# A change to a kernel

A Trainium2 kernel in Tile. Each change is traced through the code before it is run; then its result is given, and at the end why.

## The inputs

From the reference program:

~~~python
D_MODEL = 1024
BATCH = 1
SEQ = 256
DEPTH = 1
ATT_Q_HEADS = 8
ATT_KV_HEADS = 2
ATT_HEAD_DIM = 64
WINDOW = 128
ATT_BLOCK = 128
GLA_HEADS = 4
GLA_DK = 64
GLA_DV = 128
GLA_GATE_RANK = 16
GLA_GATE_NORMALIZER = 16.0
GLA_CHUNK = 64
N_EXPERTS = 32
TOP_K = 4
D_EXPERT = 1024
SWIGLU_LIMIT = 7.0
SWIGLU_ALPHA = 1.702
MOE_BLOCK = 128
NORM_EPS = 1e-6
ATT_WIDTH = ATT_Q_HEADS * ATT_HEAD_DIM
ATT_KV_WIDTH = ATT_KV_HEADS * ATT_HEAD_DIM
GLA_K_WIDTH = GLA_HEADS * GLA_DK
GLA_V_WIDTH = GLA_HEADS * GLA_DV
MIX_WIDTH = ATT_WIDTH + GLA_V_WIDTH
IN_SPLITS = (ATT_WIDTH, ATT_KV_WIDTH, ATT_KV_WIDTH, GLA_K_WIDTH, GLA_K_WIDTH, GLA_V_WIDTH, GLA_V_WIDTH, GLA_GATE_RANK)
IN_WIDTH = 2 * ATT_WIDTH + 2 * ATT_KV_WIDTH + 2 * GLA_K_WIDTH + 2 * GLA_V_WIDTH + GLA_GATE_RANK - ATT_WIDTH
D_FF = 2816
A_HEADS = 8
A_HEAD_DIM = 64
A_WIDTH = A_HEADS * A_HEAD_DIM
MOBA_BLOCK = 256
MOBA_TOPK = 3
Q_CHUNK = 64
G_GROUPS = 8
G_CHUNK = 128
G_WIDTH = 512
G_GROUP_DIM = G_WIDTH // G_GROUPS
def setup_inputs(seed=0):
    out = dict(first_inputs(seed))
    for name, value in second_inputs(seed + 1).items():
        if name != "x":
            out[name + "_2"] = value
    return out
def setup_inputs(seed=0):
    import zlib
    import numpy as np
    out = dict(_drawn_inputs(seed))
    spreads = {}
    factors = {'g_post_mix': 4.626,
     'g_post_ffn': 8.0,
     'g_gla_norm': 2.715,
     'sinks': 4.359,
     'b_router': 3.606,
     'b_mlp1': 7.807,
     'b_mlp2': 8.0,
     'ffn1_norm_2': 2.792,
     'mix_norm_2': 2.812,
     'gmlp_ln_g_2': 8.0,
     'gmlp_ln_b_2': 45.82,
     'gmlp_b_s_2': 3.798,
     'b_gate_2': 8.0,
     'ffn2_norm_2': 3.149}
    for name, (base, spread) in spreads.items():
        noise = np.random.default_rng([zlib.crc32(name.encode()), seed]).standard_normal(out[name].shape)
        drawn = base * np.exp(spread * noise) if base else spread * noise
        out[name] = __import__('jax').numpy.asarray(drawn.astype(out[name].dtype))
    for name, factor in factors.items():
        out[name] = (out[name] * factor).astype(out[name].dtype)
    return out
~~~

## The kernel

This version passes the check below. Parts that the changes do not touch are left out, as marked.

~~~python
from contextlib import ExitStack
import numpy as np
import concourse.bass as bass
import concourse.tile as tile
from concourse import mybir
from concourse.bass import ds
from concourse._compat import with_exitstack
F32 = mybir.dt.float32
F32R = mybir.dt.float32r
BF16 = mybir.dt.bfloat16
I32 = mybir.dt.int32
U32 = mybir.dt.uint32
# ... lines 13 to 16 left out
T = 256
D = 1024
KD = D // 128
NE = 32
CAP = 64
MORE = 32
# ... lines 23 to 26 left out
GB = 2
NA = 4
N0 = 3
NB = 2
NC = 3
ND = 5
IN2 = (8, 0, 9, 1, 6, 2, 7, 3, 4, 5)
NORM_AT = 5
AHEAD = 2
@with_exitstack
def body(ctx: ExitStack, tc: tile.TileContext, I, out, dbg=None, n_experts=NE):
    nc = tc.nc
    dbg = dbg or {}
    def dump(name, ap):
        if name in dbg:
            nc.gpsimd.dma_start(dbg[name], ap)
    const = ctx.enter_context(tc.tile_pool(name="const", bufs=1))
    xpool = ctx.enter_context(tc.tile_pool(name="xres", bufs=1))
    ring = ctx.enter_context(tc.tile_pool(name="ring", bufs=1))
    rst = ctx.enter_context(ExitStack())
    mconst = rst.enter_context(tc.tile_pool(name="mconst", bufs=1))
    b13 = mconst.tile([128, 2 * D], BF16, name="b13")
    oh3 = mconst.tile([128, NE], BF16, name="oh3")
    b2 = mconst.tile([32, D], F32, name="b2")
    S1 = ctx.enter_context(ExitStack())
    Y = S1.enter_context(tc.tile_pool(name="proj", bufs=1))
    S2 = ctx.enter_context(ExitStack())
    E = S2.enter_context(tc.tile_pool(name="early", bufs=1))
# ... lines 55 to 66 stand in the diff
    slot_of = {}
    tiles = {}
    where = {}
    def add(key, *parts):
        where[key] = len(chunks)
        chunks.append(parts)
    def load_more():
        while state["loaded"] < len(chunks) and slots:
            i = state["loaded"]
            s = slots.pop(0)
            if i >= s[2]:
                continue
            t = s[0].tile([128, 2048], F32, name="chunk", tag=s[1], bufs=1)
            tiles[i] = t
            slot_of[i] = s
            for view, src in chunks[i]:
                nc.sync.dma_start(view(t), src)
            state["loaded"] += 1
    def raw(key):
        return tiles[where[key]]
    def done(key):
        slots.append(slot_of[where[key]])
        load_more()
    def more_slots(stack, name, n, limit, side="left"):
        pool = stack.enter_context(tc.tile_pool(name=name, bufs=1, side=side))
# ... lines 92 to 114 left out
    for j, n in ((2, 1), (4, 2), (3, 2), (5, 2), (6, 2), (7, 2), (8, 2), (None, 3)):
        if j is not None:
            add_in(j)
        for _ in range(n):
            add_ada(*mods.pop(0))
# ... lines 120 to 127 left out
    for e in range(n_experts):
        for k in range(KD):
            add(("m1", e, k), (flat(2048), I["w_mlp1"][0, e, k * 128:(k + 1) * 128, :]))
        for k in range(4):
            add(("m2", e, k), (cols(2, 1024), I["w_mlp2"][0, e, k * 256:(k + 1) * 256, :]
                               .rearrange("(f p) d -> p f d", p=128)))
    state["moe_end"] = len(chunks)
    def add_ffn(n):
        g, u, d = (I[f"ffn{n}_w_{s}_2"][0] for s in ("gate", "up", "down"))
# ... lines 137 to 158 left out
    slots.append((Y, "chunkp", state["in_end"]))
# ... lines 160 to 170 left out
    def bcast(name, n, src, pool=const):
        t = pool.tile([128, n], F32, name=name)
        nc.scalar.dma_start(t, bass.AP(tensor=src.tensor, offset=src.offset, ap=[[0, 128], [1, n]]))
        return t
    sink_b = bcast("sink_b", 8, I["sinks"])
    rout_b = bcast("rout_b", NE, I["b_router"])
# ... lines 177 to 185 left out
    w_rt = const.tile([128, KD, NE], F32, name="w_rt")
# ... lines 187 to 203 left out
    fold = const.tile([128, NE], F32, name="fold")
# ... lines 205 to 232 left out
    slot1 = iota("slot1", CAP, 1)
    iota_e = iota("iota_e", NE, 0)
    tokid = const.tile([128, 2], F32, name="tokid")
    nc.gpsimd.iota(tokid, pattern=[[128, 2]], base=0, channel_multiplier=1, allow_small_or_imprecise_dtypes=True)
    def transpose(dst, src):
        nc.tensor.transpose(dst, src, ident)
    def split(pool, src, shape, name, tag, bufs, hi_view=None):
        hi = pool.tile(shape, F32R, name=name + "h", tag=tag + "h", bufs=bufs)
        lo = pool.tile(shape, F32R, name=name + "l", tag=tag + "l", bufs=bufs)
        nc.scalar.activation(hi, src, AF.Copy)
        nc.vector.tensor_tensor(lo, src, hi.bitcast(F32), op=OP.subtract)
        return hi, lo
    def mm3(ps, wl, xl, nk, first=True, k0=0):
        (wh, wo), (xh, xo) = wl, xl
        for k in range(nk):
            for a, b in ((wh(k), xh[:, k0 + k, :]), (wh(k), xo[:, k0 + k, :]), (wo(k), xh[:, k0 + k, :])):
                nc.tensor.matmul(ps, a, b, start=first, stop=False, skip_group_check=True)
# ... lines 250 to 261 left out
    class Rstd:
# ... lines 263 to 265 left out
        def add(self, c, square):
            if self.p is None:
                self.p = self.ps("st")
            g = c % 4
            nc.tensor.matmul(self.p[32 * g:32 * g + 32, :T], avg[:, 0:32], square, start=(c < 4), stop=(c >= 4),
                             tile_position=(0, 32 * g), skip_group_check=True)
# ... lines 272 to 274 left out
        def tokens(self):
            pool = self.pool
            if self.part is None:
                self.part_out()
            q = self.ps("st2")
            for b in range(2):
                nc.tensor.matmul(q[:, b:b + 1], self.part[:, b * 128:(b + 1) * 128], over32[:, 0:1], start=(b == 0),
                                 stop=(b == 1), skip_group_check=True)
# ... lines 283 to 286 left out
        def rows(self):
            u = self.ps("st3")
            for b in range(2):
                nc.tensor.matmul(u[:, b * 128:(b + 1) * 128], self.y[:, b:b + 1].to_broadcast([128, 128]), ident,
                                 start=(b == 0), stop=(b == 1), skip_group_check=True)
            return u[:, :T]
    def down3(banks, w, xh, xl, first):
        wh, wl = w
        for c in range(KD):
            o = banks[c // 2][:, (c % 2) * 256:(c % 2) * 256 + 256]
            cs = slice(c * 128, (c + 1) * 128)
            f = first and c % 2 == 0
            for a, b in ((wh[:, cs], xh), (wh[:, cs], xl), (wl[:, cs], xh)):
                nc.tensor.matmul(o, a, b, start=f, stop=False, skip_group_check=True)
# ... lines 301 to 304 left out
    class Units:
        def __init__(self, pool, bufs, ahead, high=0):
            self.pool, self.bufs, self.ahead, self.high = pool, bufs, ahead, high
            self.items, self.got = [], {}
            self.highs = self.lows = 0
        def plan(self, key, view, last, spec=None):
            self.items.append((key, view, last, spec))
        def high_to(self, n):
            while self.highs < min(n, len(self.items)):
# ... lines 314 to 317 left out
                nc.scalar.activation(hi if spec is None else spec(hi), view(raw(key)), AF.Copy)
                self.got[self.highs] = hi
                self.highs += 1
        def emit_to(self, n):
            while self.lows < min(n, len(self.items)):
# ... lines 323 to 326 left out
                vh, vl = (hi, lo) if spec is None else (spec(hi), spec(lo))
                nc.vector.tensor_tensor(vl, view(raw(key)), vh.bitcast(F32), op=OP.subtract)
                self.got[self.lows] = (hi, lo)
                self.lows += 1
                if last:
                    done(key)
        def get(self, i):
            self.high_to(i + 1 + self.ahead + self.high)
            self.emit_to(i + 1 + self.ahead)
            return self.got.pop(i)
# ... lines 337 to 341 left out
    class Stats:
# ... lines 343 to 357 left out
        def rows_sb(self):
            rs = self.pool.tile([128, T], F32, name="rs", tag="rs", bufs=1)
            nc.scalar.activation(rs, self.r.rows(), AF.Copy)
            return rs
    class Normed:
# ... lines 363 to 367 left out
        def high(self, c0, c1):
            for c in range(c0, c1):
                nc.scalar.activation(self.hi[:, c, :], self.x[:, c, :], AF.Copy, scale=self.gain(c))
# ... lines 371 to 380 left out
    class Pipe:
        def __init__(self):
            self.steps = []
        def start(self, g):
            if next(g, self) is not self:
                self.steps.append(g)
        def tick(self):
            self.steps = [g for g in self.steps if next(g, self) is not self]
# ... lines 389 to 391 left out
    class Attention:
# ... lines 393 to 395 left out
        def step(self, i):
            pool, qT, kT = self.pool, self.qT, self.kT(i)
            ps = [self.bank("sc0"), self.bank("sc1")]
            for s in range(2):
                r = slice(64 * s, 64 * s + 64)
                nc.tensor.matmul(ps[s][:, 128:384], qT[r, i, 128:256], kT[r, :], start=True, stop=False,
                                 skip_group_check=True)
                nc.tensor.matmul(ps[s][:, 0:128], qT[r, i, 0:128], kT[r, 0:128], start=False, stop=False,
                                 skip_group_check=True)
# ... lines 405 to 433 left out
            for h in range(2):
                pt = wps("ptp")
# ... lines 436 to 440 left out
            for b in range(2):
                for s in range(2):
# ... lines 443 to 446 left out
                    else:
                        nc.tensor.matmul(o[:, 128:256], v, PT[:, s, 2, :], start=False, stop=True,
                                         skip_group_check=True)
# ... lines 450 to 463 left out
    with ExitStack() as ph:
        P = ph.enter_context(tc.tile_pool(name="pre", bufs=1, side="right"))
# ... lines 466 to 504 left out
        def modulated(i):
# ... lines 506 to 508 left out
            pt = wps("modt")
# ... lines 510 to 534 left out
        rs = st.rows()
# ... lines 536 to 560 left out
        Z = S0.enter_context(tc.tile_pool(name="att", bufs=1, side="right"))
# ... lines 562 to 572 left out
        def to_tok(src, dst):
            pt = bps("tt")
# ... lines 575 to 608 left out
        qs, ks, kd, qe = (Z.tile([128, 2, T], F32, name=n) for n in ("qs", "ks", "kd", "qe"))
# ... lines 610 to 617 left out
        def gla_gate():
            pg = bps("gap")
            for k in range(0, KD, 4):
                for j, h in enumerate((h1h, h1l)):
                    for g in range(4):
                        nc.tensor.matmul(pg[32 * g:32 * g + 32, :T], w_ga[:, k + g, :],
                                         h[:, k + g, :].bitcast(F32),
                                         start=(k + j == 0), stop=(k + j == 5), tile_position=(0, 32 * g),
                                         skip_group_check=True)
# ... lines 627 to 685 left out
        def gla_states():
            for n in range(3):
                pkv = bps("pkv")
                r = slice(64 * (n % 2), 64 * (n % 2) + 64)
                for j in range(2):
                    nc.tensor.matmul(pkv[:, j * 256:(j + 1) * 256], kdt[r, n // 2, j, :],
                                     gv[r, n // 2, j * 256:(j + 1) * 256], start=(j == 0), stop=False,
                                     skip_group_check=True)
# ... lines 694 to 704 left out
        def gla_out():
            for b in range(2):
                po = bps("po")
                for h in range(4):
                    nc.tensor.matmul(po[:, h * 128:(h + 1) * 128], AT[:, h, b, :], gv[:, b, h * 128:(h + 1) * 128],
                                     start=(h == 0), stop=False, skip_group_check=True)
                for j in range(2):
                    for c in range(2):
# ... lines 713 to 715 left out
                        nc.tensor.matmul(po[64 * c:64 * c + 64, j * 256:(j + 1) * 256], qe[:, j, n * 64:(n + 1) * 64],
                                         sts[:, n - 1, j, :], start=False, stop=False, skip_group_check=True)
                yield
                nc.scalar.activation(o_sb[:, b], po.rearrange("p (h v) -> p h v", h=4), AF.Copy)
# ... lines 720 to 730 left out
        def gla_end(h):
            pt = bps("ot")
            for b in range(2):
                transpose(pt[:, b * 128:(b + 1) * 128], o_sb[:, b, h, :])
            yield
            of = Z.tile([128, T], F32, name="of", tag="of", bufs=4)
            nc.vector.scalar_tensor_tensor(of, pt[:, :T], 0.5, sgT[:, h, :], op0=OP.mult, op1=OP.mult)
            nc.scalar.activation(mixh[:, 4 + h, :], of, AF.Copy)
# ... lines 739 to 764 left out
        def modulate_some(n):
            for _ in range(n):
                i, k = left.pop(0)
# ... lines 768 to 770 left out
        for u in range(18):
            ps = wps("proj")
# ... lines 773 to 776 left out
            if u < 4:
                nc.scalar.activation(qT[:, u, :], z, AF.Copy)
            elif u == 4:
                nc.scalar.activation(kT, z, AF.Copy)
            elif u == 5 or 10 <= u < 14:
                tmp = Y.tile([128, T], F32, name="vtmp", tag="vtmp", bufs=2)
                nc.scalar.activation(tmp, z, AF.Copy)
                pipe.start(later(to_tok(tmp, av if u == 5 else gv[:, :, (u - 10) * 128:(u - 9) * 128])))
            elif u < 8:
                nc.scalar.activation(gkT[:, u - 6, :], z, AF.Copy)
            elif u < 10:
                nc.scalar.activation(gqT[:, u - 8, :], z, AF.Copy, scale=0.125)
# ... lines 789 to 795 left out
        S1.close()
        S3 = ph.enter_context(ExitStack())
        Y = S3.enter_context(tc.tile_pool(name="wout", bufs=1, side="right"))
# ... lines 799 to 804 left out
        for k in range(8):
            if k == 4:
                pipe.drain()
                dump("mixT", mixh.bitcast(F32))
# ... lines 809 to 813 left out
        S3.close()
        S0.close()
    S4.close()
# ... lines 817 to 820 left out
    def plan_block():
        def reg(name):
            order[name] = len(U.items)
        def plan_ffn(n, seq):
            for f in range(NF):
                seq.append(("gu", f))
                if f:
                    seq.append(("d", f - 1))
            seq.append(("d", NF - 1))
# ... lines 830 to 855 left out
    def ffn(n, x, xn, seq, x_out, gain, each=None):
        with tc.tile_pool(name=f"ffn{n}", bufs=1, side="right") as F:
            return ffn_in(F, n, x, xn, seq, x_out, gain, each)
    def ffn_in(F, n, x, xn, seq, x_out, gain, each):
# ... lines 860 to 863 left out
        rs = None
        def act(f):
            gu = F.tile([128, 2, T], F32, name="gu", tag="gu", bufs=2)
            s = F.tile([128, T], F32, name="fs", tag="fs", bufs=2)
            nc.vector.tensor_tensor(gu, gups.pop(f).rearrange("p (a t) -> p a t", a=2),
                                    rs[:, None, :].to_broadcast([128, 2, T]), op=OP.mult)
# ... lines 870 to 873 left out
        for kind, f in seq:
            if kind == "gu":
                ps = gups[f] = wps("gu")
# ... lines 877 to 881 left out
                if f == 1:
                    rs = st.rows_sb()
# ... lines 884 to 889 left out
            else:
                if dps is None:
                    dps = [acc("dn") for _ in range(4)]
                down3(dps, U.get(order[("d", n, f)]), *sp.pop(f), f == 0)
        out = None
        if gain is not None:
            out = Normed(B, x_out, gain)
        for b in range(5):
            if b < 4:
# ... lines 899 to 901 left out
                if out is not None:
# ... lines 903 to 905 left out
            if b and out is not None:
                out.low(2 * b - 2, 2 * b)
        return out
    with ExitStack() as ph:
        P = ph.enter_context(tc.tile_pool(name="moe", bufs=1, side="right"))
        RS = ph.enter_context(ExitStack())
        R = RS.enter_context(tc.tile_pool(name="route", bufs=1, side="right"))
        more_slots(rst, "ringc", NC, state["moe_end"])
        hth = P.tile([128, 2, D], F32R, name="hth")
        htl = P.tile([128, 2, D], F32R, name="htl")
        q1 = P.tile([128, 2, NE], F32, name="q1")
        gt2 = P.tile([128, 2, NE, 2], F32, name="gt2")
        nit = P.tile([128, NE], I32, name="nit")
        def select(qsl, n, w=CAP, tag="sel", bufs=2):
            sel = P.tile([128, 2, n, w], F32R, name="sel", tag=tag, bufs=bufs)
            for b in range(2):
                nc.vector.tensor_tensor(sel[:, b, 0:n, :], slot1[:, None, 0:w].to_broadcast([128, n, w]),
                                        qsl(b).to_broadcast([128, n, w]), op=OP.is_equal)
            return sel
        def gather_rows(sel, w):
            xr = P.tile([128, D], F32, name="xr", tag="xr", bufs=1)
            for q in range(2):
                p = wps("xrp")
                f = True
                for b in range(2):
                    for h in (hth, htl):
                        nc.tensor.matmul(p[0:w, :], sel[:, b], h[:, b, q * 512:(q + 1) * 512], start=f, stop=False,
                                         skip_group_check=True)
                        f = False
                nc.scalar.activation(xr[0:w, q * 512:(q + 1) * 512], p[0:w, :], AF.Copy)
            return xr
        def gather_cols(xr, w, xg):
            for q in range(0, KD, 4):
                p = wps("xgp")
                for c in range(4):
                    nc.tensor.transpose(p[:, c * w:(c + 1) * w], xr[0:w, (q + c) * 128:(q + c + 1) * 128], ident[0:w, 0:w])
                nc.vector.tensor_tensor(xg[:, q:q + 4, 0:w], p[:, 0:4 * w].rearrange("p (c s) -> p c s", c=4),
                                        modT[:, 24 + q:28 + q][:, :, None].to_broadcast([128, 4, w]), op=OP.add)
        def group_size(gi):
            return min(GB, n_experts - gi * GB)
        def group_select(gi):
            e0 = gi * GB
            n = group_size(gi)
            return select(lambda b: q1[:, b, e0:e0 + n][:, :, None], n)
        def group_tile(gi):
            return P.tile([128, KD, group_size(gi) * CAP], F32, name="xg", tag="xg", bufs=2)
        ysq = R.tile([128, KD, T], F32, name="ysq")
        yg = R.tile([128, KD, T], F32, name="yg")
        st = Rstd(R, wps)
# ... lines 955 to 958 left out
        for c in range(KD):
            nc.scalar.activation(yg[:, c, :], y_ps[c // 2][:, (c % 2) * 256:(c % 2) * 256 + 256], AF.Copy,
                                 scale=gs[:, 1, c:c + 1])
        st.tokens()
        rs = st.rows()
        x1 = xpool.tile([128, KD, T], F32, name="x1", tag="xa")
        st = Rstd(R, wps)
        pl = wps("pl")
        for c in range(0, KD, 2):
            cs = slice(c, c + 2)
            nc.vector.tensor_tensor(yg[:, cs, :], yg[:, cs, :], rs[:, None, :].to_broadcast([128, 2, T]), op=OP.mult)
            nc.vector.tensor_tensor(x1[:, cs, :], yg[:, cs, :], xT[:, cs, :], op=OP.add)
            nc.scalar.activation(ysq[:, cs, :], x1[:, cs, :], AF.Square)
            for k in (c, c + 1):
                nc.scalar.activation(yg[:, k, :], x1[:, k, :], AF.Copy, scale=gs[:, 2, k:k + 1])
                st.add(k, ysq[:, k, :])
                g = k % 4
                nc.tensor.matmul(pl[32 * g:32 * g + 32, :T], w_rt[:, k, :], yg[:, k, :], start=(k < 4), stop=(k >= 4),
                                 tile_position=(0, 32 * g), skip_group_check=True)
        dump("x1T", x1)
        slots.append((xpool, "xb", state["moe_end"]))
        load_more()
        lpart = R.tile([128, T], F32, name="lpart")
        nc.scalar.activation(lpart, pl[:, :T], AF.Copy)
        yt = st.tokens()
        pl = wps("pl2")
        for b in range(2):
            nc.tensor.matmul(pl[:, b * 32:(b + 1) * 32], lpart[:, b * 128:(b + 1) * 128], fold, start=(b == 0),
                             stop=(b == 1), skip_group_check=True)
        rt = R.tile([128, 2, NE], F32, name="rt")
# ... lines 989 to 991 left out
        dump("logits", rt)
        pts = [acc("ht") for _ in range(4)]
        for q in range(2):
            for b in range(2):
                for c in range(4):
                    transpose(pts[2 * q + b][:, c * 128:(c + 1) * 128], yg[:, q * 4 + c, b * 128:(b + 1) * 128])
                nc.scalar.activation(hth[:, b, q * 512:(q + 1) * 512], pts[2 * q + b], AF.Copy, scale=yt[:, b:b + 1])
        v8 = R.tile([128, 2, 8], F32, name="v8")
        i8 = R.tile([128, 2, 8], U32, name="i8")
        if8 = R.tile([128, 2, 8], F32, name="if8")
# ... lines 1002 to 1006 left out
        oh = R.tile([128, 2, 4, NE], F32, name="oh")
        M = R.tile([128, 2, NE], F32, name="M")
        for b in range(2):
            nc.vector.tensor_tensor(oh[:, b], iota_e[:, None, :].to_broadcast([128, 4, NE]),
                                    if8[:, b, 0:4][:, :, None].to_broadcast([128, 4, NE]), op=OP.is_equal)
        for b in range(2):
            nc.vector.tensor_reduce(M[:, b, :], oh[:, b].rearrange("p k e -> p e k"), axis=AX.X, op=OP.add)
        pp = wps("pp")
        nc.tensor.matmul(pp[:, 0:32], strict, M[:, 0, :], start=True, stop=False, skip_group_check=True)
        nc.tensor.matmul(pp[:, 32:64], ones, M[:, 0, :], start=False, stop=False, skip_group_check=True)
        nc.tensor.matmul(pp[:, 32:64], strict, M[:, 1, :], start=False, stop=False, skip_group_check=True)
        nc.tensor.matmul(pp[:, 64:96], ones, M[:, 0, :], start=False, stop=False, skip_group_check=True)
        nc.tensor.matmul(pp[:, 64:96], ones, M[:, 1, :], start=False, stop=True, skip_group_check=True)
        ex = R.tile([128, 2, 4], F32, name="ex")
        es = R.tile([128, 2, 2], F32, name="esum")
        nc.vector.tensor_tensor(ex, v8[:, :, 0:4], v8[:, :, 0:1].to_broadcast([128, 2, 4]), op=OP.subtract)
        nc.scalar.activation(ex, ex, AF.Exp)
        nc.vector.scalar_tensor_tensor(q1, pp[:, 0:64].rearrange("p (b e) -> p b e", b=2), 1.0, M,
                                       op0=OP.add, op1=OP.mult)
        sel0 = group_select(0)
        for q in range(2):
            for b in range(2):
                sl = slice(q * 512, (q + 1) * 512)
                nc.vector.scalar_tensor_tensor(htl[:, b, sl], pts[2 * q + b], yt[:, b:b + 1],
                                               hth[:, b, sl].bitcast(F32), op0=OP.mult, op1=OP.subtract)
        xg0 = group_tile(0)
        gather_cols(gather_rows(sel0, group_size(0) * CAP), group_size(0) * CAP, xg0)
        cur = sel0, xg0
        og = R.tile([128, 2, 4, NE], F32, name="og")
        nc.vector.tensor_reduce(es[:, 0, :], ex, axis=AX.X, op=OP.add)
        nc.vector.reciprocal(es[:, 1, :], es[:, 0, :])
        nc.vector.tensor_tensor(ex, ex, es[:, 1, :][:, :, None].to_broadcast([128, 2, 4]), op=OP.mult)
        for b in range(2):
            nc.vector.tensor_tensor(og[:, b], oh[:, b], ex[:, b, :][:, :, None].to_broadcast([128, 4, NE]), op=OP.mult)
            nc.vector.tensor_reduce(gt2[:, b, :, 1], og[:, b].rearrange("p k e -> p e k"), axis=AX.X, op=OP.add)
            nc.vector.tensor_copy(gt2[:, b, :, 0], tokid[:, b:b + 1].to_broadcast([128, NE]))
        ni = R.tile([128, 2, NE], F32, name="ni")
        nc.vector.tensor_scalar(ni[:, 0, :], pp[:, 64:96], float(CAP) + 0.5, None, op0=OP.is_gt)
        for j in range(CAP + MORE, T, MORE):
# ... lines 1046 to 1061 stand in the diff
        def slots_of(e, sel, w, tg, sg):
            pm = wps("pm")
            for b in range(2):
                for c in range(128 // w):
                    nc.tensor.matmul(pm[w * c:w * c + w, 0:2], sel[:, b, :].bitcast(F32), gt2[:, b, e, :],
                                     start=(b == 0), stop=(b == 1), skip_group_check=True, tile_position=(0, w * c))
            nc.vector.tensor_copy(tg, pm[:, 0:2])
            nc.vector.tensor_scalar(sg, iota_t, pm[:, 0:1], None, op0=OP.is_equal)
        def blocks(us, w):
            n = 128 // w
            return [(us[i // n][w * (i % n):w * (i % n) + w, :], i, w * (i % n)) for i in range(4)]
        def up_start(us, w, e):
            for u, i, c in blocks(us, w):
                nc.tensor.matmul(u, oh3[:, e:e + 1].to_broadcast([128, w]), b13[:, i * 512:(i + 1) * 512], start=True,
                                 stop=False, skip_group_check=True, tile_position=(0, c))
        def up_k(us, w, wt, k, x):
# ... lines 1078 to 1085 stand in the diff
                l = P.tile([128, 256], F32, name="l", tag="l", bufs=2)
                nc.vector.tensor_scalar(g, uv[:, :, 0], 7.0, None, op0=OP.min)
                nc.scalar.activation(s, g, AF.Sigmoid, scale=1.702)
# ... lines 1089 to 1097 stand in the diff
        def down_q(yp, w, wt, q, aT, part=None):
            n = 128 // w
            m = D // n
            r, c = divmod(q, n)
            for h in range(2):
                a = aT[:, (2 * r + h) * 128 + c * w:(2 * r + h) * 128 + (c + 1) * w]
                for d in range(n):
                    o = h * D + d * m
                    if part is not None:
                        if o // 512 != part:
                            continue
                        o %= 512
                    nc.tensor.matmul(yp[w * d:w * d + w, 0:m], a, wt[:, o:o + m],
                                     start=(q + h == 0), stop=(q + h == 4), skip_group_check=True,
                                     tile_position=(0, w * d))
        def rows_out(yp, w, tg, tag="y"):
            m = w * D // 128
            yh = P.tile([128, m], F32R, name="yh", tag=tag + "h", bufs=1)
            yl = P.tile([128, m], F32R, name="yl", tag=tag + "l", bufs=1)
            nc.scalar.activation(yh, yp[:, 0:m], AF.Copy, scale=tg[:, 1:2])
            nc.vector.scalar_tensor_tensor(yl, yp[:, 0:m], tg[:, 1:2], yh.bitcast(F32), op0=OP.mult, op1=OP.subtract)
            return yh, yl
        def spread(rows, w, sg):
            for dd in range(w // 16):
                for dh in range(128 // w):
                    p = slice(w * dh, w * dh + w)
                    for y in rows:
                        nc.tensor.matmul(o_view(dh * (w // 16) + dd), y[p, dd * 128:(dd + 1) * 128], sg[p, :],
                                         start=False, stop=False, skip_group_check=True, tile_position=(w * dh, 0))
        NX = (T - CAP) // MORE
        tgx = P.tile([128, 2], F32, name="tgx")
        sgx = P.tile([128, T], F32R, name="sgx")
        ax = P.tile([128, 1, 256], F32, name="ax")
        aTx = P.tile([128, 256], F32, name="aTx")
        xgx = P.tile([128, KD, MORE], F32, name="xgx")
        def next_slots(e, done):
            nc.vector.tensor_scalar(q1[:, :, e:e + 1], q1[:, :, e:e + 1], -float(done), None, op0=OP.add)
            sel = select(lambda b: q1[:, b, e:e + 1][:, :, None], 1, MORE, "selx", 1)[:, :, 0]
            slots_of(e, sel, MORE, tgx, sgx)
            gather_cols(gather_rows(sel, MORE), MORE, xgx)
        def further(e):
            def load(key, n):
                wt = P.tile([128, 512], F32, name="wx", tag="wx", bufs=2)
                (view, src), = chunks[where[key]]
                if len(src.shape) == 2:
                    src = src[:, n * 512:(n + 1) * 512]
                else:
                    src = src[:, n // 2, (n % 2) * 512:(n % 2) * 512 + 512]
                nc.gpsimd.dma_start(wt, src)
                return wt
            next_slots(e, MORE)
            us = [wps("v")]
            up_start(us, MORE, e)
            for k in range(KD):
                for u, i, c in blocks(us, MORE):
# ... lines 1153 to 1232 stand in the diff
        plan_block()
        U.emit_to(1)
        spread(*late)
        st = Stats(B, wps)
        for q in range(4):
            st.square(2 * q, o_ps[q].rearrange("p (a t) -> p a t", a=2))
        st.add()
        E = ph.enter_context(tc.tile_pool(name="moe_end", bufs=1, side="right"))
        og = E.tile([128, KD, T], F32, name="og2")
        st.part_out()
        for c in range(KD):
            nc.scalar.activation(og[:, c, :], o_view(c), AF.Copy, scale=gs[:, 3, c:c + 1])
        st.tokens()
        U.emit_to(2)
        rs = st.rows()
        x2 = xpool.tile([128, KD, T], F32, name="x2", tag="xb")
        xn = Normed(B, x2, vcol("ffn1_norm_2"))
        for c in range(0, KD + 2, 2):
            if c < KD:
                cs = slice(c, c + 2)
                nc.vector.tensor_tensor(x2[:, cs, :], og[:, cs, :], rs[:, None, :].to_broadcast([128, 2, T]), op=OP.mult)
                nc.vector.tensor_tensor(x2[:, cs, :], x2[:, cs, :], x1[:, cs, :], op=OP.add)
                xn.high(c, c + 2)
            if c:
                xn.low(c - 2, c)
        dump("x2T", x2)
    x3 = xpool.tile([128, KD, T], F32, name="x3", tag="xa")
    xn = ffn(1, x2, xn, seq1, x3, vcol("mix_norm_2"))
    dump("x3T", x3)
    pipe = Pipe()
    with ExitStack() as mx:
        Q = mx.enter_context(tc.tile_pool(name="mix2", bufs=1, side="right"))
# ... lines 1265 to 1271 left out
        m2 = mx.enter_context(ExitStack())
        W = m2.enter_context(tc.tile_pool(name="mix2a", bufs=1, side="right"))
# ... lines 1274 to 1276 left out
        m3 = m2.enter_context(ExitStack())
        W3 = m3.enter_context(tc.tile_pool(name="mix2b", bufs=1, side="right"))
        lng = W3.tile([128, 512], F32, name="lng")
        lnb = W3.tile([128, 512], F32, name="lnb")
        for t, s in ((lng, I["gmlp_ln_g_2"]), (lnb, I["gmlp_ln_b_2"])):
            nc.gpsimd.dma_start(t, bass.AP(tensor=s.tensor, offset=s.offset, ap=[[0, 128], [1, 512]]))
# ... lines 1283 to 1287 left out
        def turned(src, dst, scale=None):
            for a in range(2):
                pt = acc("tt2")
                for b in range(2):
                    transpose(pt[:, b * 128:(b + 1) * 128], src[:, a, b * 128:(b + 1) * 128])
                d = dst[:, :, a * 128:(a + 1) * 128]
                yield
                if scale is None:
                    nc.scalar.activation(d, pt[:, :256].rearrange("p (b c) -> p b c", b=2), AF.Copy)
                else:
                    for b in range(2):
                        nc.scalar.activation(d[:, b, :], pt[:, b * 128:(b + 1) * 128], AF.Copy, scale=scale[:, b:b + 1])
        def gelu2(ps, rs, dst, j):
            z = W3.tile([128, 2, T], F32, name="z", tag="z", bufs=2)
            t = W3.tile([128, 2, T], F32, name="ge", tag="ge", bufs=2)
            nc.vector.tensor_tensor(z, ps, rs[:, None, :].to_broadcast([128, 2, T]), op=OP.mult)
# ... lines 1304 to 1308 left out
            d = ug[:, j:j + 2, :] if dst is None else W3.tile([128, 2, T], F32, name="vt2", tag="vt2", bufs=1)
            nc.vector.scalar_tensor_tensor(d, t, 1.0, z, op0=OP.add, op1=OP.mult)
            if dst is not None:
                yield
                yield from turned(d, dst)
        def values2(ps, dst):
            d = W3.tile([128, 2, T], F32, name="vt2", tag="vt2", bufs=1)
            nc.scalar.activation(d, ps, AF.Copy)
            yield
            yield from turned(d, dst, st.r.y)
        def spatial_weights(ws, wT):
            for q in range(2):
                pt = acc("wst")
                for g in range(4):
                    transpose(pt[:, g * 128:(g + 1) * 128], ws[:, q * 4 + g, :])
                nc.scalar.activation(wT[:, q * 4:q * 4 + 4, :], pt.rearrange("p (g i) -> p g i", g=4), AF.Copy)
# ... lines 1325 to 1343 left out
        def spatial(i):
            pm = acc("mx")
            for s in range(2):
                nc.tensor.matmul(pm[64 * s:64 * s + 64, :T], ident[0:32, 2 * i + s:2 * i + s + 1].to_broadcast([32, 64]),
                                 bs[:, None, :].to_broadcast([32, 2, 128]), start=True, stop=False,
                                 skip_group_check=True)
            for b in range(2):
                for s in range(2):
                    g = 2 * i + s
                    nc.tensor.matmul(pm[64 * s:64 * s + 64, b * 128:(b + 1) * 128], vg[:, b, g * 64:(g + 1) * 64],
                                     wT[:, g, :], start=False, stop=False, skip_group_check=True)
# ... lines 1355 to 1357 left out
            nc.scalar.activation(gmh[:, i, :], t, AF.Copy)
# ... lines 1359 to 1361 left out
        rs = None
        held = []
        for n, j in enumerate(IN2):
            ps = wps("z2")
            for a in range(2):
# ... lines 1367 to 1376 left out
                elif 2 * n + a == 2:
                    rs = st.rows_sb()
# ... lines 1379 to 1381 left out
            held.append((j, ps.rearrange("p (a t) -> p a t", a=2)))
            while rs is not None and held:
                k, z = held.pop(0)
                i = 2 * (k % 2)
                if k < 2:
                    nc.scalar.activation(q2[:, i:i + 2, :], z, AF.Copy)
                elif k < 4:
                    nc.vector.tensor_tensor(k2[:, i:i + 2, :], z, rs[:, None, :].to_broadcast([128, 2, T]), op=OP.mult)
                elif k < 6:
                    pipe.start(values2(z, v2[:, :, i * 128:(i + 2) * 128]))
                else:
                    pipe.start(gelu2(z, rs, None if k < 8 else vg[:, :, i * 128:(i + 2) * 128], i))
# ... lines 1394 to 1399 left out
        for j in range(8):
            ps = wps("gt")
# ... lines 1402 to 1410 left out
            nc.vector.tensor_tensor(g, ps.rearrange("p (a t) -> p a t", a=2), rs[:, None, :].to_broadcast([128, 2, T]),
# ... lines 1412 to 1415 left out
        dump("gm2", gmh.bitcast(F32))
        dump("att2", ath.bitcast(F32))
        m3.close()
        m2.close()
        W = mx.enter_context(tc.tile_pool(name="mix2d", bufs=1, side="right"))
        mgh = W.tile([128, KD, T], F32R, name="mgh")
        mgl = W.tile([128, KD, T], F32R, name="mgl")
        def merged(c, ps):
# ... lines 1424 to 1427 left out
            nc.scalar.activation(mgh[:, c, :], g[:, 0, :], AF.Copy)
            yield
            nc.vector.tensor_tensor(mgl[:, c, :], g[:, 0, :], mgh[:, c, :].bitcast(F32), op=OP.subtract)
        for j in range(2):
            for a in range(2):
                ua, ug = (U.get(order[(s, j, a)]) for s in ("ba", "bg"))
                for o in range(2):
                    ps = wps("br")
# ... lines 1436 to 1442 left out
        for j in range(4):
            for a in range(2):
                c = 2 * j + a
                ps = wps("o2")
# ... lines 1447 to 1452 left out
        dump("x4T", x4)
# ... lines 1454 to 1456 left out
    st = Stats(B, wps)
    fin = B.tile([128, KD, T], F32, name="fin", tag="nhi", bufs=1)
    def last(b):
        for c in (2 * b, 2 * b + 1):
            nc.scalar.activation(fin[:, c, :], x5[:, c, :], AF.Copy, scale=fg(c))
        st.square(2 * b, x5[:, 2 * b:2 * b + 2, :])
    ffn(2, x4, xn, seq2, x5, None, last)
    dump("x5T", x5)
    for q in range(2):
        for c in range(4 * q, 4 * q + 4):
            for b in range(2):
                if c == 4 * q:
                    pts.append(acc("fin"))
# ... lines 1470 to 1474 left out
    for b in range(2):
        for q in range(2):
            sl = slice(q * 512, (q + 1) * 512)
            if q:
                nc.scalar.activation(o_tok[:, b, sl], pts[2 * q + b], AF.Copy, scale=y[:, b:b + 1])
# ... lines 1480 to 1503 left out
~~~

## The check

Each version is built for the chip and then run in the instruction-level simulator with its race detector on. The run must end, and the outputs must be finite and agree with the reference within bounds. A version can fail by a data race, a semaphore race, a deadlock, NaN or inf, wrong values, a read of memory that it has not written, or a refusal by the build. The simulator fills memory that was never written with NaN and refuses most reads of bytes that still belong to an earlier tile. Tile gives a tile its slot at its first write; tiles of one tag take their slots in the order in which the code first writes them, while other ready work may be reordered; a deadlock over slots is found when the kernel is built. The race detector takes semaphore waits and drains, with what follows from them, as order. Queue order serves between TensorE's matmuls and transposes, except in the row-tile case below; on another engine it does not order a compute instruction's write after an earlier compute instruction's read, whatever the distance. It also counts as data races, when nothing orders them, two engines on one PSUM bank and 32-partition quadrant, reads included; two matmuls from different row tiles of one tiling mode into one bank and quadrant; and two Pool instructions in which different Q7 cores both read or both write the same 16 partitions, the cores being counted from each operand's start partition. A wait on an engine's compute instruction covers its earlier compute instructions. Most reads of SBUF or PSUM bytes last written under another tensor's name are refused, padding included.

## Change 1, to the kernel above

~~~diff
--- before.py
+++ after.py
@@ -55,12 +55,17 @@
     S4 = ctx.enter_context(ExitStack())
     FC = S4.enter_context(tc.tile_pool(name="first", bufs=1, side="right"))
     psA = ctx.enter_context(tc.tile_pool(name="psA", bufs=4, space=bass.MemoryType.PSUM))
-    psW = ctx.enter_context(tc.tile_pool(name="psW", bufs=4, space=bass.MemoryType.PSUM))
+    SW = ctx.enter_context(ExitStack())
+    banks = {"w": SW.enter_context(tc.tile_pool(name="psW", bufs=4, space=bass.MemoryType.PSUM))}
     ctx.enter_context(tc.manual_schedule())
     def acc(name):
         return psA.tile([128, 512], F32, name=name, tag="acc")
     def wps(name):
-        return psW.tile([128, 512], F32, name=name, tag="w")
+        if len(banks) == 1:
+            return banks["w"].tile([128, 512], F32, name=name, tag="w")
+        tags = banks["tags"]
+        tags.append(tags.pop(0))
+        return banks["w"].tile([128, 512], F32, name=name, tag=tags[-1], bufs=1)
     chunks = []
     state = {"loaded": 0}
     slots = [(ring, f"chunk{i}", 10 ** 9) for i in range(NA)]
@@ -1046,16 +1051,15 @@
             nc.vector.tensor_scalar(ni[:, 1, :], pp[:, 64:96], float(j) + 0.5, None, op0=OP.is_gt)
             nc.vector.tensor_tensor(ni[:, 0, :], ni[:, 0, :], ni[:, 1, :], op=OP.add)
         nc.vector.tensor_copy(nit, ni[:, 0, :])
-        gd = R.tile([128, 2, NE], F32, name="gd")
+        gd = P.tile([128, 2, NE], F32, name="gd")
         gT = P.tile([32, T], F32, name="gT")
         nc.vector.tensor_copy(gd, gt2[:, :, :, 1])
-        pt = wps("gtp")
-        for b in range(2):
-            transpose(pt[0:32, b * 128:(b + 1) * 128], gd[:, b, :])
-        nc.scalar.activation(gT, pt[0:32, :T], AF.Copy)
-        dump("gT", gT)
         RS.close()
         more_slots(rst, "ringd", ND, state["moe_end"])
+        SW.close()
+        MW = ph.enter_context(ExitStack())
+        banks["w"] = MW.enter_context(tc.tile_pool(name="psM", bufs=1, space=bass.MemoryType.PSUM))
+        banks["tags"] = ["w0", "w1"]
         o_ps = [acc("moe_o") for _ in range(4)]
         def o_view(c):
             return o_ps[c // 2][:, (c % 2) * 256:(c % 2) * 256 + 256]
@@ -1078,8 +1082,9 @@
             for u, i, c in blocks(us, w):
                 nc.tensor.matmul(u, x, wt[:, i * 512:(i + 1) * 512], start=False, stop=(k == KD - 1),
                                  skip_group_check=True, tile_position=(0, c))
-        def glu(us, a_sb):
-            for r, u in enumerate(us):
+        def glu(us, a_sb, rs=(0,)):
+            for r in rs:
+                u = us[r]
                 uv = u.rearrange("p (f s) -> p f s", s=2)
                 g = P.tile([128, 256], F32, name="g", tag="g", bufs=2)
                 s = P.tile([128, 256], F32, name="s", tag="s", bufs=2)
@@ -1089,9 +1094,8 @@
                 nc.vector.tensor_scalar(l, uv[:, :, 1], -7.0, 7.0, op0=OP.max, op1=OP.min)
                 nc.vector.tensor_tensor(g, g, s, op=OP.mult)
                 nc.vector.scalar_tensor_tensor(a_sb[:, r, :], l, 1.0, g, op0=OP.add, op1=OP.mult)
-        def turn(a_sb, w, aT):
-            pt = wps("apt")
-            for r in range(w // 32):
+        def turn(a_sb, rs, aT, pt):
+            for r in rs:
                 for h in range(2):
                     transpose(pt[:, (2 * r + h) * 128:(2 * r + h + 1) * 128], a_sb[:, r, h * 128:(h + 1) * 128])
                 nc.scalar.activation(aT[:, r * 256:(r + 1) * 256], pt[:, r * 256:(r + 1) * 256], AF.Copy)
@@ -1153,80 +1157,96 @@
                     nc.tensor.matmul(u, xgx[:, k, :], load(("m1", e, k), i), start=False, stop=(k == KD - 1),
                                      skip_group_check=True, tile_position=(0, c))
             glu(us, ax)
-            turn(ax, MORE, aTx)
+            turn(ax, (0,), aTx, wps("apt"))
             yp = wps("yp")
             for q in range(4):
                 for n in range(4):
                     down_q(yp, MORE, load(("m2", e, q), n), q, aTx, n)
             spread(rows_out(yp, MORE, tgx, "yx"), MORE, sgx)
-        def slot_tiles(e, sel, j):
-            tg = P.tile([128, 2], F32, name="tg", tag="tg", bufs=2)
-            sg = P.tile([128, T], F32R, name="sg", tag="sg", bufs=2)
-            slots_of(e, sel[:, :, j], CAP, tg, sg)
-            return tg, sg
         ng = -(-n_experts // GB)
         ahead = late = None
-        nxt = slot_tiles(0, cur[0], 0)
         for e in range(n_experts):
             gi, j = divmod(e, GB)
-            tg, sg = nxt
-            aT = P.tile([128, 512], F32, name="aT", tag="aT", bufs=2)
+            look = j == 0 and gi + 1 < ng
+            sel, xg = cur
             more = nc.values_load(nit[0:1, e:e + 1], min_val=0, max_val=NX)
+            if look:
+                nsel = group_select(gi + 1)
+            us = [banks["w"].tile([128, 512], F32, name=f"u{i}", tag=f"u{i}") for i in range(2)]
+            def up(i, ks, us=us, xg=xg, e=e, j=j):
+                for k in ks:
+                    for u, n, c in blocks(us, CAP)[2 * i:2 * i + 2]:
+                        nc.tensor.matmul(u, xg[:, k, j * CAP:(j + 1) * CAP], raw(("m1", e, k))[:, n * 512:(n + 1) * 512],
+                                         start=False, stop=(k == KD - 1), skip_group_check=True, tile_position=(0, c))
+            up_start(us, CAP, e)
+            for k in range(3):
+                up(0, (k,))
+                up(1, (k,))
+            if late is not None:
+                spread(*late)
+            else:
+                pt = wps("gtp")
+                for b in range(2):
+                    transpose(pt[0:32, b * 128:(b + 1) * 128], gd[:, b, :])
+                nc.scalar.activation(gT, pt[0:32, :T], AF.Copy)
+                dump("gT", gT)
+                for c in range(KD):
+                    nc.tensor.matmul(o_view(c), b2[:, c * 128:(c + 1) * 128], gT, start=(c % 2 == 0), stop=False,
+                                     skip_group_check=True)
+            if look:
+                w = group_size(gi + 1) * CAP
+                xr = gather_rows(nsel, w)
+            for k in range(3, 5):
+                up(0, (k,))
+                up(1, (k,))
+            if look:
+                nxg = group_tile(gi + 1)
+                gather_cols(xr, w, nxg)
+                ahead = nsel, nxg
+            up(0, range(5, KD))
+            up(1, range(5, KD))
             with tc.If(more > 0):
                 next_slots(e, CAP)
+                vs = [wps("v")]
+                up_start(vs, MORE, e)
+                for k in range(KD):
+                    up_k(vs, MORE, raw(("m1", e, k)), k, xgx[:, k, :])
+                glu(vs, ax)
+            for k in range(KD):
+                done(("m1", e, k))
             a_sb = P.tile([128, 2, 256], F32, name="a_sb", tag="a_sb", bufs=1)
-            vs = [wps("v")]
-            us = [wps("u0"), wps("u1")]
-            up_start(us, CAP, e)
-            for h in range(2):
-                ks = range(4 * h, 4 * h + 4)
-                for k in ks:
-                    up_k(us, CAP, raw(("m1", e, k)), k, cur[1][:, k, j * CAP:(j + 1) * CAP])
-                with tc.If(more > 0):
-                    if h == 0:
-                        up_start(vs, MORE, e)
-                    for k in ks:
-                        up_k(vs, MORE, raw(("m1", e, k)), k, xgx[:, k, :])
-                    if h:
-                        glu(vs, ax)
-                if h:
-                    glu(us, a_sb)
-                for k in ks:
-                    done(("m1", e, k))
-                if h == 0:
-                    if late is not None:
-                        spread(*late)
-                    else:
-                        for c in range(KD):
-                            nc.tensor.matmul(o_view(c), b2[:, c * 128:(c + 1) * 128], gT, start=(c % 2 == 0), stop=False,
-                                             skip_group_check=True)
-            if j == 0 and gi + 1 < ng:
-                nsel = group_select(gi + 1)
-                xr = gather_rows(nsel, group_size(gi + 1) * CAP)
-            if e + 1 < n_experts:
-                nxt = slot_tiles(e + 1, (cur if j < GB - 1 else ahead)[0], (e + 1) % GB)
-            turn(a_sb, CAP, aT)
+            aT = P.tile([128, 512], F32, name="aT", tag="aT", bufs=1)
+            tg = P.tile([128, 2], F32, name="tg", tag="tg", bufs=1)
+            sg = P.tile([128, T], F32R, name="sg", tag="sg", bufs=1)
+            glu(us, a_sb)
+            slots_of(e, sel[:, :, j], CAP, tg, sg)
+            pt = wps("apt")
+            turn(a_sb, (0,), aT, pt)
+            glu(us, a_sb, (1,))
             yp = wps("yp")
-            for q in range(4):
+            down_q(yp, CAP, raw(("m2", e, 0)), 0, aT)
+            turn(a_sb, (1,), aT, pt)
+            for q in range(1, 4):
                 down_q(yp, CAP, raw(("m2", e, q)), q, aT)
-            late = rows_out(yp, CAP, tg), CAP, sg
-            if j == 0 and gi + 1 < ng:
-                xg = group_tile(gi + 1)
-                gather_cols(xr, group_size(gi + 1) * CAP, xg)
-                ahead = nsel, xg
-            if j == GB - 1:
-                cur = ahead
+            tags, banks["tags"] = banks["tags"], ["u0", "u1"]
             with tc.If(more > 0):
-                turn(ax, MORE, aTx)
-                yp = wps("yp")
+                turn(ax, (0,), aTx, wps("apt"))
+                yx = wps("yp")
                 for q in range(4):
-                    down_q(yp, MORE, raw(("m2", e, q)), q, aTx)
-                spread(rows_out(yp, MORE, tgx, "yx"), MORE, sgx)
+                    down_q(yx, MORE, raw(("m2", e, q)), q, aTx)
+                spread(rows_out(yx, MORE, tgx, "yx"), MORE, sgx)
                 with tc.If(more > 1):
                     with tc.For_i(1, more, 1):
                         further(e)
+            banks["tags"] = tags
             for q in range(4):
                 done(("m2", e, q))
+            late = rows_out(yp, CAP, tg), CAP, sg
+            if j == GB - 1:
+                cur = ahead
+        MW.close()
+        del banks["tags"]
+        banks["w"] = ctx.enter_context(tc.tile_pool(name="psV", bufs=4, space=bass.MemoryType.PSUM))
         rst.close()
         B = ctx.enter_context(tc.tile_pool(name="blk2", bufs=1))
         U = Units(B, 5, AHEAD, 1)
~~~

### Trace

1. The hunks in order.
 - Hunk 1: pool `psW` (4 bufs, tag "w") moves into its own stack `SW`, held in `banks["w"]`; `wps` either uses tag "w" or rotates `banks["tags"]` with bufs=1.
 - Hunk 2: `gd` moves from R to P; the `gtp` transposes and the `gT` copy leave this place; `SW.close()`, then pool `psM` opens with tags w0 and w1.
 - Hunks 3 and 4: `glu` takes `rs`, `turn` takes `rs` and a given `pt`.
 - Hunk 5: the expert loop is rewritten. u0 and u1 have their own tags; the m1 chunks are released after a conditional block; aT, tg, sg use bufs=1; within the last If the tags become u0 and u1. After the loop psM closes and `psV` opens with 4 banks.

2. PSUM banks. psA has 4, psM has w0, w1, u0, u1 at one bank each, total 8. During `SW` there were 4+4. `psV` has 4. Each `wps` tile is [128,512] F32, 2048 bytes, one bank. The count fits.

3. Stack order. `psA` is entered on ctx and `psW` on `SW`; `SW` is an ExitStack on ctx, closed early at hunk 2. Is psW the top of the PSUM stack then? Only psA lies below it among the printed lines, so it is. `MW` sits on `ph`, which closes it after `P`-side pools otherwise; it is explicitly closed, and `psV` then opens on ctx. The PSUM stack is separate from the SBUF sides. `psV` stays until the end, above psA.

4. Held tiles across `SW.close()`. `pp` in `ni` and `q1` reads is last read by the `tensor_scalar` lines before the close. `pts` come from `acc`. `Rstd(R, wps)` and `y_ps` are earlier. Later `Stats(B, wps)` is built after psV exists; `wps` is a closure that looks in `banks`. With `del banks["tags"]`, `len(banks)` is 1 again, so tag "w" of psV. With "tags" present, `len(banks)` is 2. That closes.

5. Is `gd` written before its read? `nc.vector.tensor_copy(gd, gt2[:, :, :, 1])` writes it in P, and the e=0 block transposes it. It lives in P, so `RS.close()` does not free it. Growth in P is 2*32*4 = 256 bytes; aT drops 2048, tg 8, sg 1024. The rest are unchanged. P shrinks in total.

6. Rotation for e=0. Start tags [w0, w1]. `late` is None: `gtp` gives w0, tags [w1, w0]. look is true (gi=0, ng=16): `gather_rows` takes xrp twice, w1 and w0; `gather_cols` takes xgp twice, w1 and w0. tags [w1, w0]. The If: `next_slots` takes pm w1, xrp w0, w1, xgp w0, w1; then vs takes w0. These six allocations leave [w1, w0]. Then `slots_of` pm takes w1, `apt` takes w0, `yp` takes w1. Now [w0, w1].

7. Does a held tile lose its bank? `pt` (w0) is used by `turn` (0,) and by `turn` (1,) after `yp` (w1) is allocated, and nothing takes w0 between. `yp` (w1) is held past the second If to `rows_out`. The If uses tags u0, u1: `apt` takes u1 or u0, after `glu(us,a_sb,(1,))` has read u1 and u0's last read was earlier. `tags.append(tags.pop(0))` on ["u0","u1"] gives u0 to `apt`, u1 to `yp`. Both us are finished. The inner `further`: pm u0, xrp u1, u0, xgp u1, u0, then `us = [wps("v")]` takes u1, `apt` u0, `yp` u1; `v` in u1 is read by `glu` before. In that loop `sgx` and `tgx` are single. No held tile is overtaken. Next, yx is read by `rows_out` before `further` starts.

8. Inside the first If, `vs` (w0) is written across k=0..7 and read by `glu(vs, ax)` in the same If. Before it, `next_slots` uses w1 and w0 in turn, each read promptly. `ax` is kept until the last If, which writes `aTx`. `glu(us, ax)` with rs=(0,) writes `a_sb[:, 0, :]`, and ax is [128,1,256]. In that first If no `pt` or `yp` of this expert exists. That is clean.

9. Does `next_slots` corrupt something read later? It subtracts 64 from `q1[:, :, e:e+1]`. `sel` for e was built by `group_select` before, with e inside `cur[0]`, and `slots_of(e, sel[:, :, j], ...)` uses that tile, not q1. For j=1, `sel` was selected in the group earlier. `nsel` covers experts of the next group only. The values stand.

10. `sel` with bufs=2: cur and nsel. `group_select(gi+1)` at gi=1 takes the slot of group 0's sel, last read in e=1's `slots_of`, already issued. `group_tile(gi+1)` for `xg`, bufs=2: slot of group gi-1, whose last reads are in `up` of that group's j=1. Both fit. `up` binds `xg` by default argument, and j=1 keeps `cur` until its end: at e=1 `cur = ahead`.

11. tg and sg with bufs=1. At e: `slots_of` first writes tg, sg of e, while `late` holds sg of e-1. Its `spread(*late)` is issued after k=2 of e, before the new tile's first write. So the old one's readers precede. `rows_out` of e reads tg. yh and yl are bufs=1: `late` is spread before the next `rows_out`. The last, e=31, is spread after `plan_block`, and P is still open. Its inputs are SBUF and its output is in psA, so psM closing does not matter.

12. Chunks. `raw(("m1", e, k))` needs 8 m1 chunks held at once, because `done` for all eight now follows the If, where before four were released halfway. Slots: NA=4, N0, NB=2, NC=3, ND=5 plus "xb" and "chunkp". Is there a deadlock? `load_more` at trace time assigns a slot only when one is free; `tiles[where[key]]` would raise KeyError otherwise. The ring in the MoE phase is 4 + NC 3 + ND 5 + xb 1 = 13 at least, plus possibly NB. m1 8 + m2 4 = 12. Expert e needs chunks in order: 8 m1 held, with m2 of e only after 8 are released. 13 covers it.

13. Accumulation flags. `up_start` writes u0 through two column blocks, start=True at partitions 0-63 and 64-127, K = NE rows (oh3 128). The two blocks use separate quadrants. `up(i, ks)` takes `blocks(us, CAP)[2*i:2*i+2]`; n=2, blocks 0,1 are us[0], 2,3 are us[1]. Block index n runs to the correct `wt` columns. stop at k=7 from `range(5, KD)`. `range(5,8)` with 0..2 and 3,4 covers all eight. In gtp, start values unset are those of transposes.

14. `down_q` order: q=0 reads `aT` columns (2r+h)*128 + c*64 with r=0, c=0: 0:64 and 128:192, written by `turn` (0,). q=1 is r=0, c=1; q=2, 3 read r=1, columns 256 up, written by the second `turn`, which precedes q in 1..3. In `pt`, TensorE writes (1,) transposes in bank w0 columns 256-511 while ScalarE has read columns 0-255; one tile, same-bank accesses by two engines are serialized by Tile. `start=(q+h==0)` writes bits for quadrants once, h=0; the q+h==4 stop is as before.

15. o_ps start. `acc("moe_o")` tiles first get written at e=0 by the b2 matmuls with start at c%2==0, and `spread` for late comes at e=1. But the last If of e=0 spreads sgx into `o_view` after that, start=False, so the b2 start comes first. In the first If there is no spread. The order holds. `gT` is written by ScalarE under its own name before the b2 matmuls; `dump` is a no-op.

16. Does the w-bank handover across the tags swap deadlock? Under manual scheduling, a tile's slot is given at first write, releases come with its last reader. e=1's u0 is allocated after e=0's If used u0, in order. At e=1, tags [w0, w1]: `late` branch takes none; look false; If uses w0,w1,w0,w1,w0 then vs w1; pm w0, apt w1, yp w0. At e=2, [w1, w0]: xrp w1, but e=1's yp is w0, read by `rows_out` already. Fine. `v`: when the If starts at e=1, e=0's yp in w1 is likewise read by `rows_out`.

17. Conditional tiles. `xgx`, `ax`, `aTx`, `tgx`, `sgx` are written in the first If and read in the second under the same `more`. `more` is loaded once per e. `ax` write under If 1 and read under If 2 match.

18. Mixed tile sizes. `spread` uses row tiles (64*dh, 0) into `o_view(dh*4+dd)`: dh=0 gives banks 0,1, dh=1 gives 2,3. With w=32, dh*2+dd: each row tile owns one bank. Against neighbours: `late` spread at e follows `up` matmuls in u banks, separate. The If spread (32-row tiles) of e now precedes the `late` spread of e in time, with e+1's up matmuls between. A 64-row and a 32-row tile are different modes. Before e's If spread comes q=3 `down_q` with (0, 32d) column tiles. The rule named covers one mode, and within a mode each row tile of `spread` keeps its own banks.

19. Weighing: no fault found. The riskiest access is `yp` held in a w bank across the last If, closed by `banks["tags"] = ["u0", "u1"]`, followed by the eight m1 chunks held together, closed by the slot count. The forecast is a pass, with some doubt about left-out slot setup.

Verdict before the run: it passes the check (chance of passing: 77 in 100).

### Result

The version passed the check.

## Why change 1 passed

A near version deadlocked:

~~~text
DeadlockException: Deadlock detected!
Tile yp_2269 (needed by I-2270, InstMatmult from kernel.py::1114) is waiting for a slot of tag 'w1' of pool 'psM' (bufs=1); all of that tag's slots are held by apt_2250.
If the tiles on a line above must be live at the same time, raise bufs= for their tag or give some of them another tag.
  line 1520, in kernel: with tile.TileContext(nc) as tc:
~~~

From that version to this one:

~~~diff
--- before.py
+++ after.py
@@ -1220,7 +1220,7 @@
             sg = P.tile([128, T], F32R, name="sg", tag="sg", bufs=1)
             glu(us, a_sb)
+            slots_of(e, sel[:, :, j], CAP, tg, sg)
             pt = wps("apt")
             turn(a_sb, (0,), aT, pt)
-            slots_of(e, sel[:, :, j], CAP, tg, sg)
             glu(us, a_sb, (1,))
             yp = wps("yp")
~~~

The tightest place is the bank under `pt = wps("apt")`. Both `turn` calls need it, and between them `yp = wps("yp")` is first written by `down_q(yp, CAP, raw(("m2", e, 0)), 0, aT)`. `wps` alternates two tags with `bufs=1`, so tiles an even number of calls apart share a slot.

In the passing order the calls are pm, apt, yp. At e=0, five calls (gtp, two xrp, two xgp) and six in the first If come before, so pm takes w1, apt w0 and yp w1. pm has been read by `slots_of` and can leave. The parity at e=1 is reversed, but apt and yp still differ.

The near version called `slots_of` after `turn(a_sb, (0,), aT, pt)`. The calls became apt w1, pm w0, yp w1. The first write of yp needed w1, while apt still had to serve `turn(a_sb, (1,), aT, pt)`, written after it. That is the message: `yp_2269` waits for 'w1', held by `apt_2250`. The deciding rule is in the message and the code: a `bufs=1` tag has one slot, requested at first write and freed only after the holder's last use, and under `tc.manual_schedule()` TensorE issues its instructions in the order written. Putting `slots_of` before `pt = wps("apt")` keeps the two apart. The near version gave no program, so nothing reached a chip.

The trace in hindsight. The forecast was right. Step 6's rotation (pm w1, apt w0, yp w1) and step 7's "nothing takes w0 between" decide it; both recount correctly. Step 19 names yp across the last If as the riskiest access, but the near run shows that apt held across the first writing of yp was the tighter one.

Step 13 is false in "K = NE rows": `oh3` and `b13` have 128 partitions, so K is 128. Step 18 is false in "now precedes": in the kernel before the change the If spread of e also ran before the late spread of e. Step 3 is false in saying that `ph` would close `MW` after the P-side pools: an exit stack closes in reverse order and `MW` was entered after `P`, so it would close before `P`. Step 17 is false for `aTx`, which `turn(ax, (0,), aTx, wps("apt"))` writes in the second If, and for `xgx`, which `up_k` reads in the first If and which the second If reads only in `further`, after `next_slots` has written it again.

Step 12's 13 slots rest on left-out slot lines; the pass settles that the chunk ring builds. It also settles the build doubts of steps 3 and 16.

To carry over. When a rotation over single-buffer PSUM tags replaces a shared pool, count the rotation calls between the allocation of each tile that stays in use and every tile first written before its last use; moving one helper that allocates can put two live tiles on one tag.
